# A change to a kernel

A Trainium2 kernel in Tile. Each change is traced through the code before it is run; then its result is given, and at the end why.

## The inputs

From the reference program:

~~~python
D_MODEL = 1024
BATCH = 1
SEQ = 1024
DEPTH = 2
GRID_W = 64
CTX_LEN = 256
EPS = 1e-6
LRU_WIDTH = D_MODEL
LRU_HEADS = 8
LRU_HEAD_DIM = LRU_WIDTH // LRU_HEADS
LRU_C = 8.0
CONV_W = 4
CONV_LEFT = 2
FNET_WIDTH = D_MODEL
FNET_GROUPS = 4
FNET_GROUP_DIM = FNET_WIDTH // FNET_GROUPS
EVEN_IN = 2 * (LRU_WIDTH + FNET_WIDTH)
EVEN_MIX = LRU_WIDTH + FNET_WIDTH
RET_HEADS = 4
RET_QK_DIM = D_MODEL // RET_HEADS
RET_V_DIM = 2 * D_MODEL // RET_HEADS
RET_QK = RET_HEADS * RET_QK_DIM
RET_MIX = RET_HEADS * RET_V_DIM
ODD_IN = 2 * RET_QK + 2 * RET_MIX
CHUNK = 128
ROPE_THETA = 10000.0
ROPE_FREQS = RET_QK_DIM // 4
kernel_name = 'hybrid_rglru_fourier_retention_prefix_trunk'
_drawn_inputs = setup_inputs
def setup_inputs(seed: int = 0):
    key = jax.random.key(seed)
    ks = jax.random.split(key, 21)
    n_even = (DEPTH + 1) // 2
    n_odd = DEPTH // 2
    f32 = jnp.float32
    def nrm(k, shape, scale):
        return scale * jax.random.normal(k, shape, f32)
    u = jax.random.uniform(ks[16], (n_even, 2, LRU_WIDTH), f32, 0.9, 0.999)
    a = u ** (1.0 / LRU_C)
    base_lg = jnp.log1p(-jnp.exp2(-5.0 - jnp.arange(RET_HEADS, dtype=f32)))
    return {
        'x': nrm(ks[0], (BATCH, SEQ, D_MODEL), 1.0),
        'c': nrm(ks[1], (BATCH, D_MODEL), 1.0),
        'ctx': nrm(ks[2], (BATCH, CTX_LEN, D_MODEL), 1.0),
        'c_ctx': nrm(ks[3], (D_MODEL,), 1.0),
        'mod_w': nrm(ks[4], (DEPTH, D_MODEL, 3 * D_MODEL), D_MODEL ** -0.5),
        'mod_b': nrm(ks[5], (DEPTH, 3 * D_MODEL), 0.01),
        'pre_g': 1.0 + nrm(ks[6], (DEPTH, D_MODEL), 0.02),
        'post_g': 1.0 + nrm(ks[7], (DEPTH, D_MODEL), 0.02),
        'mix_w_in': nrm(ks[8], (n_even, D_MODEL, EVEN_IN), D_MODEL ** -0.5),
        'mix_w_out': nrm(ks[9], (n_even, EVEN_MIX, D_MODEL), EVEN_MIX ** -0.5),
        'conv_w': nrm(ks[10], (n_even, CONV_W, LRU_WIDTH), CONV_W ** -0.5),
        'conv_b': nrm(ks[11], (n_even, LRU_WIDTH), 0.01),
        'lru_wa': nrm(ks[12], (n_even, 2, LRU_HEADS, LRU_HEAD_DIM, LRU_HEAD_DIM), LRU_HEAD_DIM ** -0.5),
        'lru_ba': nrm(ks[13], (n_even, 2, LRU_WIDTH), 0.01),
        'lru_wx': nrm(ks[14], (n_even, 2, LRU_HEADS, LRU_HEAD_DIM, LRU_HEAD_DIM), LRU_HEAD_DIM ** -0.5),
        'lru_bx': nrm(ks[15], (n_even, 2, LRU_WIDTH), 0.01),
        'lru_lam': jnp.log(a) - jnp.log1p(-a),
        'fnet_w': nrm(ks[17], (n_even, FNET_GROUPS, FNET_GROUP_DIM, FNET_GROUP_DIM), FNET_GROUP_DIM ** -0.5),
        'ret_w_in': nrm(ks[18], (n_odd, D_MODEL, ODD_IN), D_MODEL ** -0.5),
        'ret_w_out': nrm(ks[19], (n_odd, RET_MIX, D_MODEL), RET_MIX ** -0.5),
        'ret_log_gamma': base_lg * jnp.exp(nrm(ks[20], (n_odd, 2, RET_HEADS), 0.05)),
    }
def setup_inputs(seed=0):
    import zlib
    import numpy as np
    out = dict(_drawn_inputs(seed))
    spreads = {}
    factors = {'post_g': 2.754, 'conv_b': 4.414, 'lru_ba': 30.412, 'lru_bx': 8.0}
    for name, (base, spread) in spreads.items():
        noise = np.random.default_rng([zlib.crc32(name.encode()), seed]).standard_normal(out[name].shape)
        drawn = base * np.exp(spread * noise) if base else spread * noise
        out[name] = jnp.asarray(drawn.astype(out[name].dtype))
    for name, factor in factors.items():
        out[name] = (out[name] * factor).astype(out[name].dtype)
    return out
~~~

## The kernel

This version passes the check below. Parts that the changes do not touch are left out, as marked.

~~~python
from contextlib import ExitStack
import numpy as np
import concourse.bass as bass
import concourse.tile as tile
from concourse import mybir
F32 = mybir.dt.float32
F32R = mybir.dt.float32r
AF = mybir.ActivationFunctionType
ALU = mybir.AluOpType
AX = mybir.AxisListType
PSUM = bass.MemoryType.PSUM
DRAM = bass.MemoryType.DRAM
P = 128
D = 1024
T = 1024
TC = 256
NT = T + TC
KT = D // P
EPS = 1e-6
H = 4
NCH = T // P
CHUNKS = [(0, 256), (256, 512), (768, 512)]
def build(nc, tc, I, out, dbg=None):
    ctx = ExitStack()
    with ctx:
        _build(ctx, nc, tc, I, out, dbg or {})
def _build(ctx, nc, tc, I, out, dbg):
    def mm(o, a, b, start, stop):
        nc.tensor.matmul(o, lhsT=a, rhs=b, start=start, stop=stop)
    def low(o, x, h, eng=None):
        hh = h.bitcast(F32)
        if eng is nc.gpsimd:
            nc.gpsimd.tensor_tensor(out=o, in0=x, in1=hh, op=ALU.subtract)
        else:
            nc.vector.tensor_tensor(out=o, in0=x, in1=hh, op=ALU.subtract)
    def split(x, h, l, he="a", le="v"):
        if he == "a":
            nc.scalar.copy(h, x)
        else:
            nc.vector.tensor_copy(h, x)
        low(l, x, h, nc.gpsimd if le == "g" else None)
    def acc3(o, ah, al, bh, bl, start, stop):
        mm(o, ah, bh, start, False)
        mm(o, ah, bl, False, False)
        mm(o, al, bh, False, stop)
    def pool(name, bufs=1, side=None, space=None):
        kw = dict(name=name, bufs=bufs)
        if side:
            kw["side"] = side
        if space:
            kw["space"] = space
        if space is not DRAM:
            kw["reuse_waits"] = "tile"
        return tc.alloc_tile_pool(**kw)
    dram = pool("dram", space=DRAM)
    yb_d = dram.tile([KT, P, NT], F32, name="yb_d")
    x1_d = dram.tile([KT, P, T], F32, name="x1_d")
    qs_d = dram.tile([H, P, NCH, 384], F32, name="qs_d")
    k_d = dram.tile([H, 10, P, 256], F32, name="k_d")
    v_d = dram.tile([H, 10, P, 512], F32, name="v_d")
    g_d = dram.tile([H, P, NCH, 4, P], F32, name="g_d")
    cp = pool("const")
    ones = cp.tile([P, P], F32, name="ones")
    nc.vector.memset(ones, 1.0)
    eps_t = cp.tile([P, 1], F32, name="eps_t")
    nc.vector.memset(eps_t, EPS)
    ident = cp.tile([P, P], F32, name="ident")
    nc.scalar.dma_start(ident, I["ident"])
    sel = cp.tile([P, 2], F32, name="sel")
    nc.scalar.dma_start(sel, I["sel"])
    modb = cp.tile([P, 2, 24], F32, name="modb")
    nc.scalar.dma_start(modb, I["modb"])
    gcol = cp.tile([P, 2, 2, 8], F32, name="gcol")
    nc.scalar.dma_start(gcol, I["gcol"])
    convw = cp.tile([P, 5, 8], F32, name="convw")
    nc.scalar.dma_start(convw, I["convw"])
    lrub = cp.tile([P, 3, 2, 8], F32, name="lrub")
    nc.scalar.dma_start(lrub, I["lrub"])
    cc = cp.tile([P, 8, 2], F32, name="cc")
    nc.scalar.dma_start(cc, I["cc"])
    s32 = cp.tile([P, 8, 32], F32, name="s32")
    nc.vector.memset(s32, 0.0)
    nc.scalar.activation(s32[:, :, 0:2], cc, AF.Silu)
    gs = cp.tile([P, 2, 8, 2], F32, name="gs")
    sh = cp.tile([P, 2, 8, 2], F32, name="sh")
    gp = cp.tile([P, 2, 8, 2], F32, name="gp")
    sc1 = cp.tile([P, 2, 8], F32, name="sc1")
    nc.vector.tensor_scalar(out=sc1, in0=modb[:, :, 8:16], scalar1=1.0, scalar2=None, op0=ALU.add)
    sp8 = cp.tile([P, 2, 8], F32, name="sp8")
    sn8 = cp.tile([P, 2, 8], F32, name="sn8")
    def softplus():
        t = [cp.tile([P, 2, 8], F32, name=f"spt{i}") for i in range(5)]
        lam = lrub[:, 2]
        nc.vector.tensor_scalar(out=t[0], in0=lam, scalar1=-1.0, scalar2=None, op0=ALU.mult)
        nc.vector.tensor_tensor(out=t[1], in0=t[0], in1=lam, op=ALU.max)
        nc.scalar.activation(t[2], t[1], AF.Exp, scale=-1.0)
        nc.vector.tensor_scalar(out=t[3], in0=t[2], scalar1=2.0, scalar2=None, op0=ALU.add)
        nc.vector.reciprocal(t[1], t[3])
        nc.vector.tensor_tensor(out=t[2], in0=t[2], in1=t[1], op=ALU.mult)
        nc.vector.tensor_tensor(out=t[3], in0=t[2], in1=t[2], op=ALU.mult)
        nc.vector.tensor_scalar(out=t[4], in0=t[3], scalar1=1.0 / 19, scalar2=None, op0=ALU.mult)
        for n in (17, 15, 13, 11, 9, 7, 5, 3):
            nc.vector.scalar_tensor_tensor(out=t[4], in0=t[4], scalar=1.0 / n, in1=t[3], op0=ALU.add, op1=ALU.mult)
        nc.vector.scalar_tensor_tensor(out=t[4], in0=t[4], scalar=1.0, in1=t[2], op0=ALU.add, op1=ALU.mult)
        nc.vector.tensor_scalar(out=t[0], in0=t[0], scalar1=0.0, scalar2=None, op0=ALU.max)
        nc.vector.scalar_tensor_tensor(out=t[4], in0=t[4], scalar=2.0, in1=t[0], op0=ALU.mult, op1=ALU.add)
        nc.vector.tensor_scalar(out=sp8, in0=t[4], scalar1=8.0, scalar2=None, op0=ALU.mult)
        nc.vector.tensor_scalar(out=sn8, in0=t[4], scalar1=-8.0, scalar2=None, op0=ALU.mult)
    def mod_piece(pl, psl, src):
        raw = pl.tile([P, 8, 256], F32, tag="modw", name="modw")
        nc.sync.dma_start(raw, src)
        a = psl.tile([P, 512], F32, tag="aux", name="mod_a", bufs=4)
        for k in range(8):
            j = k % 4
            nc.tensor.matmul(a[32 * j:32 * j + 32, 0:256], lhsT=s32[:, k, :], rhs=raw[:, k, :],
                             start=(k < 4), stop=(k >= 4), tile_position=(0, 32 * j))
        r = pl.tile([P, 256], F32, tag="modr", name="modr")
        nc.vector.tensor_copy(r, a[:, 0:256])
        c4 = psl.tile([P, 512], F32, tag="aux", name="mod_c", bufs=4)
        for h in range(2):
            mm(c4[:, 2 * h:2 * h + 2], r[:, h * P:(h + 1) * P], sel, True, True)
        return c4
    def mod_pre(pl, psl, l, f):
        c4 = mod_piece(pl, psl, I["modA"][l, f])
        nc.vector.tensor_scalar(out=sh[:, l, f, :], in0=c4[:, 0:2], scalar1=modb[:, l, f:f + 1], scalar2=None, op0=ALU.add)
        nc.vector.tensor_scalar(out=gs[:, l, f, :], in0=c4[:, 2:4], scalar1=sc1[:, l, f:f + 1],
                                scalar2=gcol[:, 0, l, f:f + 1], op0=ALU.add, op1=ALU.mult)
    def mod_gate(pl, psl, l, i):
        c4 = mod_piece(pl, psl, I["modG"][l, i])
        for h in range(2):
            f = 2 * i + h
            nc.vector.tensor_scalar(out=gp[:, l, f, :], in0=c4[:, 2 * h:2 * h + 2], scalar1=modb[:, l, 16 + f:17 + f],
                                    scalar2=gcol[:, 1, l, f:f + 1], op0=ALU.add, op1=ALU.mult)
    def rstd_into(r, ss):
        nc.scalar.activation(r, ss, AF.Sqrt, bias=eps_t, scale=1.0 / D)
        nc.vector.reciprocal(r, r)
    xp = pool("xop")
    def xtile(k):
        return (xp.tile([P, NT], F32R, tag=f"xh{k}", name=f"xh{k}"), xp.tile([P, NT], F32R, tag=f"xl{k}", name=f"xl{k}"))
    wp = pool("w0", side="right")
    fc = pool("fconst")
    ps = pool("ps0", space=PSUM)
    def wtile(src, off=0):
        raw = wp.tile([P, 8, P], F32, tag="wr", name="wr", bufs=2)
        wh = wp.tile([P, 8, P], F32R, tag="wh", name="wh", bufs=2)
        wl = wp.tile([P, 8, P], F32R, tag="wl", name="wl", bufs=2)
        if off:
            with tc.high_priority(offset=off):
                nc.sync.dma_start(raw, src)
                split(raw, wh, wl)
        else:
            nc.sync.dma_start(raw, src)
            split(raw, wh, wl)
        return wh, wl
    hx = [None] * KT
    sp = pool("start")
    xr = []
    for f in range(KT):
        t = sp.tile([P, NT], F32, tag=f"xr{f}", name=f"xr{f}")
# ... lines 160 to 162 left out
    sst = [ps.tile([P, 512], F32, tag="mm", name="ss", bufs=4) for _ in CHUNKS]
    for f in range(KT):
        for i, (c0, cn) in enumerate(CHUNKS):
            sq = sp.tile([P, 512], F32, tag="sq", name="sq", bufs=3)
            nc.scalar.activation(sq[:, :cn], xr[f][:, c0:c0 + cn], AF.Square)
            mm(sst[i][:, :cn], ones, sq[:, :cn], f == 0, f == KT - 1)
    rs = sp.tile([P, NT], F32, name="rs")
    for i, (c0, cn) in enumerate(CHUNKS):
        rstd_into(rs[:, c0:c0 + cn], sst[i][:, :cn])
    for f in range(KT):
        mod_pre(sp, ps, 0, f)
        hx[f] = xtile(f)
        hh, hl = hx[f]
        for c0, cn in CHUNKS:
# ... lines 177 to 183 left out
    def proj0(n, off):
        wh, wl = wtile(I["win"][n], off)
        for c0, cn in CHUNKS:
            o = ps.tile([P, 512], F32, tag="mm", name="pj", bufs=4)
            for k in range(KT):
                hh, hl = hx[k]
                acc3(o[:, :cn], wh[:, k, :], wl[:, k, :], hh[:, c0:c0 + cn], hl[:, c0:c0 + cn], k == 0, k == KT - 1)
            yield c0, cn, o
    dft = {}
    cts = fc.tile([P, 260], F32, name="cts")
    nc.scalar.dma_start(cts, I["dftx"])
    cd = fc.tile([P, 2, 2, 256], F32, name="cd")
    nc.scalar.dma_start(cd, I["cd"])
    dh = fc.tile([P, 2, 1028], F32R, name="dh")
    dl = fc.tile([P, 2, 1028], F32R, name="dl")
    COSE, COSO, SINE, SINO = (0, 258), (258, 256), (514, 256), (770, 258)
    fp = pool("four")
    for j in range(2):
        for b in range(2):
            s = slice(b * 514, (b + 1) * 514)
            dr = fp.tile([P, 514], F32, tag="fw", name="dr", bufs=1)
            nc.scalar.dma_start(dr, I["dftc"][:, j, s])
            split(dr, dh[:, j, s], dl[:, j, s])
    for g in range(4):
        fw = fp.tile([P, 2, 256], F32, tag="fw", name="fw")
        nc.sync.dma_start(fw, I["fw"][g])
        cw = []
        for m in range(2):
            pc = ps.tile([P, 2, 256], F32, tag="aux", name="cwp", bufs=4)
# ... lines 213 to 215 left out
            f_ = fp.tile([P, 2, 256], F32, tag=f"cwf{m}", name=f"cwf{m}")
            h_ = fp.tile([P, 2, 256], F32R, tag=f"cwh{m}", name=f"cwh{m}")
            l_ = fp.tile([P, 2, 256], F32R, tag=f"cwl{m}", name=f"cwl{m}")
# ... lines 219 to 223 left out
        for ct in range(2):
            z = fp.tile([P, NT + 2], F32, tag="z", name="z", bufs=1)
# ... lines 226 to 230 left out
            s2 = fp.tile([P, 4], F32, tag="zsp", name="zsp", bufs=2)
            zz = []
            for e, op in ((0, ALU.add), (1, ALU.subtract)):
                w = fp.tile([P, 512], F32, tag=f"ze{e}", name=f"ze{e}", bufs=1)
                wc = fp.tile([P, P], F32, tag=f"zc{e}", name=f"zc{e}", bufs=2)
# ... lines 236 to 239 left out
                wh = fp.tile([P, 512], F32R, tag=f"zh{e}", name=f"zh{e}", bufs=2)
                wl = fp.tile([P, 512], F32R, tag=f"zl{e}", name=f"zl{e}", bufs=2)
# ... lines 242 to 247 left out
        A = {}
        Ac = []
        for e in range(2):
            f_, h_, l_ = cw[e]
            for par in range(2):
                pa = ps.tile([P, 2, 256], F32, tag="aux", name="pa", bufs=4)
# ... lines 254 to 258 left out
                ah = fp.tile([P, 2, 256], F32R, tag=f"ah{e}{par}", name="ah")
                al = fp.tile([P, 2, 256], F32R, tag=f"al{e}{par}", name="al")
                split(pa, ah, al)
                A[e, par] = (ah, al)
            pa = ps.tile([P, 2, 256], F32, tag="aux", name="pac", bufs=4)
            for ct in range(2):
                mm(pa[:, 0, :], zf[ct][e][0], f_[:, ct, :], ct == 0, ct == 1)
            a = fp.tile([P, 256], F32, tag=f"ac{e}", name="ac")
            nc.scalar.copy(a, pa[:, 0, :])
            Ac.append(a)
        for ct in range(2):
            cs = slice(ct * P, (ct + 1) * P)
            pn = ps.tile([P, 512], F32, tag="aux", name="pn", bufs=4)
            for k in range(2):
                mm(pn[:, 0:2], cw[0][0][:, k, cs], zsp[k][:, 0:2], k == 0, k == 1)
            nb = fp.tile([P, 4], F32, tag="nb", name="nb", bufs=2)
            nc.vector.tensor_copy(nb[:, 0:2], pn[:, 0:2])
            nc.vector.tensor_scalar(out=nb[:, 2:4], in0=pn[:, 0:2], scalar1=-1.0, scalar2=None, op0=ALU.mult)
            def dftmm(e, par, blk):
                o = ps.tile([P, 512], F32, tag="aux", name="pd", bufs=4)
                b0, bn = blk
                ah, al = A[e, par]
                for j in range(2):
                    acc3(o[:, :bn], ah[:, j, cs], al[:, j, cs], dh[:, j, b0:b0 + bn], dl[:, j, b0:b0 + bn], j == 0, j == 1)
                return o
            pe = dftmm(0, 0, COSE)
            po = dftmm(0, 1, COSO)
            spe = fp.tile([P, 258], F32, tag="spe", name="spe")
            nc.scalar.activation(spe[:, 0:258:2], pe[:, 0:258:2], AF.Identity, bias=nb[:, 0:1], scale=1.0)
            nc.scalar.activation(spe[:, 1:258:2], pe[:, 1:258:2], AF.Identity, bias=nb[:, 2:3], scale=1.0)
            u = fp.tile([P, 256], F32, tag="u", name="u")
# ... lines 290 to 294 left out
            sqe = fp.tile([P, 256], F32, tag="sqe", name="sqe")
            nc.scalar.copy(sqe, qe[:, 0:256])
            v = fp.tile([P, 256], F32, tag="v", name="v")
# ... lines 298 to 300 left out
            y = fp.tile([P, NT], F32, tag="y", name="y", bufs=2)
            L = TC
# ... lines 303 to 308 left out
            pcx = ps.tile([P, 2, 130], F32, tag="aux", name="pcx", bufs=4)
            for e in range(2):
                mm(pcx[:, e, :], Ac[e][:, cs], cts[:, e * 130:(e + 1) * 130], True, True)
            spc = fp.tile([P, 130], F32, tag="spc", name="spc")
# ... lines 313 to 316 left out
            for c0, cn, o in proj0(24 + 2 * g + ct, 120):
                s = fp.tile([P, 512], F32, tag="sgb", name="sgb", bufs=2)[:, :cn]
# ... lines 319 to 325 left out
    yap = pool("ya", side="right")
    lp = pool("lru")
    ya = []
    softplus()
    NZ = NT + 2
    ZCH = [(0, 256), (258, 512), (770, 512)]
    last_sqrt = None
    def after(ins, prev):
        if prev is not None:
            tc.add_manual_dep(ins, prev.name, mybir.DependencyInfo(mybir.DependencyClass.NoSync, mybir.DependencyReason.DATA),
                              reason="table order")
    for n in range(8):
        xa = lp.tile([P, NZ + 4], F32, tag="xa", name="xa", bufs=1)
# ... lines 339 to 341 left out
        for c0, cn, o in proj0(n, 140):
            d0 = c0 + 2 if c0 == 0 else c0 + 4
            nc.scalar.copy(xa[:, d0:d0 + cn], o[:, :cn])
        z = lp.tile([P, NZ], F32, tag="z", name="zl", bufs=1)
        nc.scalar.activation(z, xa[:, 0:NZ], AF.Identity, bias=convw[:, 4, n:n + 1], scale=convw[:, 0, n:n + 1])
# ... lines 347 to 352 left out
        zh = lp.tile([P, NZ], F32R, tag="zh", name="zlh", bufs=1)
        zl = lp.tile([P, NZ], F32R, tag="zl", name="zll", bufs=1)
        split(z, zh, zl, le="g")
        gr = lp.tile([P, 4, P], F32, tag="gr", name="gr", bufs=1)
        gh = lp.tile([P, 4, P], F32R, tag="gh", name="gh", bufs=2)
        gl = lp.tile([P, 4, P], F32R, tag="gl", name="gl", bufs=2)
        with tc.high_priority(offset=100):
            nc.sync.dma_start(gr, I["lruw"][n])
            split(gr, gh, gl)
        yt = yap.tile([P, NT], F32, tag=f"ya{n}", name=f"ya{n}")
        first_sig = []
        prev_y = {}
        steps = []
        for d in range(2):
            order = [0, 1, 2] if d == 0 else [0, 2, 1]
            for ci in order:
                steps.append((d, ci))
        rt, it, tt, at = {}, {}, {}, {}
        lastins = last_sqrt
        sigs = []
        for d, ci in steps:
            z0, cn = ZCH[ci]
            for gi, dst in ((0, rt), (1, it)):
                o = ps.tile([P, 512], F32, tag="aux", name="pg", bufs=4)
                acc3(o[:, :cn], gh[:, 2 * d + gi, :], gl[:, 2 * d + gi, :], zh[:, z0:z0 + cn], zl[:, z0:z0 + cn], True, True)
                t = lp.tile([P, 512], F32, tag=f"g{gi}", name=f"g{gi}", bufs=3)
                ins = nc.scalar.activation(t[:, :cn], o[:, :cn], AF.Sigmoid, bias=lrub[:, gi, d, n:n + 1], scale=1.0)
                sigs.append(ins)
                dst[d, ci] = t
        hprev = {}
        for d, ci in steps:
            z0, cn = ZCH[ci]
            r, i_ = rt[d, ci][:, :cn], it[d, ci][:, :cn]
            t = lp.tile([P, 512], F32, tag="tt", name="tt", bufs=2)[:, :cn]
            nc.scalar.activation(t, r, AF.Tanh, scale=sp8[:, d, n:n + 1])
            nc.scalar.activation(r, r, AF.Exp, scale=sn8[:, d, n:n + 1])
            a2 = lp.tile([P, 512], F32, tag="a2", name="a2", bufs=1)[:, :cn]
            nc.scalar.activation(a2, r, AF.Square)
            nc.vector.scalar_tensor_tensor(out=t, in0=a2, scalar=1.0, in1=t, op0=ALU.add, op1=ALU.mult)
            nc.scalar.activation(t, t, AF.Sqrt)
            nc.vector.tensor_tensor(out=i_, in0=i_, in1=z[:, z0:z0 + cn], op=ALU.mult)
            nc.vector.tensor_tensor(out=t, in0=t, in1=i_, op=ALU.mult)
            y0 = CHUNKS[ci][0]
            if d == 0:
                o = yt[:, y0:y0 + cn]
                init = 0.0 if ci == 0 else yt[:, y0 - 1:y0]
                nc.vector.tensor_tensor_scan(out=o, data0=r, data1=t, initial=init, op0=ALU.mult, op1=ALU.add)
            else:
                hb = lp.tile([P, 512], F32, tag="hb", name="hb", bufs=3)
                init = 0.0 if ci == 0 else hprev["b"]
                nc.vector.tensor_tensor_scan(out=hb[:, 0:cn][:, ::-1], data0=r[:, ::-1], data1=t[:, ::-1], initial=init,
                                             op0=ALU.mult, op1=ALU.add)
                hprev["b"] = hb[:, 0:1]
                hprev[ci] = hb
        for ci in (0, 2, 1):
            y0, cn = CHUNKS[ci]
            nc.vector.tensor_tensor(out=yt[:, y0:y0 + cn], in0=yt[:, y0:y0 + cn], in1=hprev[ci][:, :cn], op=ALU.add)
        for c0, cn, o in proj0(16 + n, 140):
            s = lp.tile([P, 512], F32, tag="sga", name="sga", bufs=2)[:, :cn]
            nc.scalar.activation(s, o[:, :cn], AF.Sigmoid)
            nc.vector.tensor_tensor(out=s, in0=o[:, :cn], in1=s, op=ALU.mult)
            nc.vector.tensor_tensor(out=yt[:, c0:c0 + cn], in0=yt[:, c0:c0 + cn], in1=s, op=ALU.mult)
        ya.append(yt)
        if "ya" in dbg:
            nc.sync.dma_start(dbg["ya"][n], yt)
    lp.release()
    ap_ = pool("acc")
    acc = [ap_.tile([P, NT], F32, tag=f"acc{f}", name=f"acc{f}") for f in range(KT)]
    ep = pool("ep")
    yx = []
    for k in range(KT):
        hh, hl = xtile(k)
        raw = ep.tile([P, NT], F32, tag="ybr", name="ybr", bufs=2)
# ... lines 426 to 428 left out
    def outproj0(f, half, xs):
        wh, wl = wtile(I["wout0"][f, half], 120)
        for c0, cn in CHUNKS:
            o = ps.tile([P, 512], F32, tag="mm", name="po", bufs=4)
            for k in range(KT):
                hh, hl = xs[k]
                acc3(o[:, :cn], wh[:, k, :], wl[:, k, :], hh[:, c0:c0 + cn], hl[:, c0:c0 + cn], k == 0, k == KT - 1)
            yield c0, cn, o
    for f in range(KT):
        for c0, cn, o in outproj0(f, 1, yx):
            nc.scalar.copy(acc[f][:, c0:c0 + cn], o[:, :cn])
    ax = []
    for k in range(KT):
        hh, hl = xtile(k)
        split(ya[k], hh, hl)
        ax.append((hh, hl))
    ssum = ep.tile([P, NT], F32, name="ssum")
    for f in range(KT):
        for c0, cn, o in outproj0(f, 0, ax):
# ... lines 448 to 451 left out
            else:
                sq = ep.tile([P, 512], F32, tag="sq", name="sq", bufs=2)[:, :cn]
# ... lines 454 to 457 left out
    yap.release()
    wp.release()
    mp = pool("modp", side="right")
    for i in range(4):
        mod_gate(mp, ps, 0, i)
    for f in range(KT):
        mod_pre(mp, ps, 1, f)
    for i in range(4):
        mod_gate(mp, ps, 1, i)
    hx = [xtile(f) for f in range(KT)]
    np_ = pool("normp")
    for ci, (c0, cn) in enumerate(CHUNKS):
        s = slice(c0, c0 + cn)
        j = 1 if ci == 0 else 0
        o = ps.tile([P, 512], F32, tag="aux", name="ssb", bufs=4)
        mm(o[:, :cn], ones, ssum[:, s], True, True)
        r = np_.tile([P, 512], F32, tag="rs", name="rs1", bufs=2)[:, :cn]
        rstd_into(r, o[:, :cn])
        o2 = ps.tile([P, 512], F32, tag="aux", name="ssb2", bufs=4)
        for f in range(KT):
            xi = np_.tile([P, 512], F32, tag="xi", name="xi", bufs=2)[:, :cn]
# ... lines 479 to 486 left out
            sq = ep.tile([P, 512], F32, tag="sq", name="sq", bufs=2)[:, :cn]
            nc.scalar.activation(sq, acc[f][:, s], AF.Square)
            mm(o2[:, :cn], ones, sq, f == 0, f == KT - 1)
        r2 = np_.tile([P, 512], F32, tag="rs", name="rs2", bufs=2)[:, :cn]
# ... lines 491 to 498 left out
    mp.release()
# ... lines 500 to 503 left out
    ps = pool("ps1", space=PSUM)
# ... lines 505 to 507 left out
    rope = rp.tile([P, 2, T], F32, name="rope")
    nc.sync.dma_start(rope, I["rope"])
    mskE = rp.tile([P, 4, P], F32, name="mskE")
    nc.sync.dma_start(mskE, I["mskE"])
    lg = lc.tile([P, 8], F32, name="lg")
    nc.sync.dma_start(lg, I["lg"].partition_broadcast(P))
    kx = lc.tile([P, 6], F32, name="kx")
    nc.sync.dma_start(kx, I["kx"])
    qx = lc.tile([P, 2, P], F32, name="qx")
    nc.sync.dma_start(qx, I["qx"])
    qd = lc.tile([P, H, 2, P], F32, name="qd")
    kd = lc.tile([P, H, 6], F32, name="kd")
    cdec = lc.tile([P, 8], F32, name="cdec")
    msk = rp.tile([P, H, P], F32, name="msk")
    for d in range(2):
        for h in range(H):
# ... lines 524 to 527 left out
            t = rp.tile([P, P], F32, tag="mt", name="mt", bufs=2)
# ... lines 529 to 534 left out
    nc.scalar.activation(cdec, lg, AF.Exp, scale=128.0)
    nc.vector.tensor_scalar(out=kd, in0=kd, scalar1=1.0 / 16, scalar2=None, op0=ALU.mult)
    def w1tile(i, off):
        raw = w1.tile([P, 8, 256], F32, tag="wr", name="wr1", bufs=2)
        wh = w1.tile([P, 8, 256], F32R, tag="wh", name="wh1", bufs=2)
        wl = w1.tile([P, 8, 256], F32R, tag="wl", name="wl1", bufs=2)
        with tc.high_priority(offset=off):
            nc.sync.dma_start(raw, I["w1"][i])
            split(raw, wh, wl)
        return wh, wl
    fp = pool("fstage")
    for h in range(H):
        qs = fp.tile([P, NCH, 384], F32, tag="qs", name="qs", bufs=1)
        kt_ = fp.tile([P, 2, T], F32, tag="kt", name="kt", bufs=1)
        for which in range(2):
            wh, wl = w1tile(h * 6 + which, 150)
            for hf in range(2):
                c0 = TC + hf * 512
                pp = []
                for m in range(2):
                    o = ps.tile([P, 512], F32, tag="mm", name="pqk", bufs=4)
# ... lines 556 to 562 left out
                tm = [fp.tile([P, 512], F32, tag=f"rt{i}", name=f"rt{i}", bufs=1) for i in range(4)]
# ... lines 564 to 576 left out
            if which == 1:
                for j in range(2):
                    o = ps.tile([P, 512], F32, tag="v", name="pkc", bufs=2)
# ... lines 580 to 583 left out
                    t = fp.tile([P, 256], F32, tag="ks", name="ks", bufs=3)
                    nc.scalar.copy(t, o[:, 0:256])
                    nc.sync.dma_start(k_d[h, j], t)
        for c in range(NCH):
            cs = slice(c * P, (c + 1) * P)
            o = ps.tile([P, 384], F32, tag="kt", name="pkt", bufs=2)
            for m in range(2):
                nc.tensor.transpose(o[:, m * P:(m + 1) * P], kt_[:, m, cs], ident)
            t = fp.tile([P, 256], F32, tag="ks", name="ks", bufs=3)
# ... lines 593 to 598 left out
        for vh in range(2):
            wh, wl = w1tile(h * 6 + 2 + vh, 150)
            for j in range(10):
                o = ps.tile([P, 512], F32, tag="v", name="pv", bufs=2)
# ... lines 603 to 606 left out
                t = fp.tile([P, 256], F32, tag="vs", name="vs", bufs=3)
                nc.scalar.copy(t, o[:, 0:256])
                nc.sync.dma_start(v_d[h, j, :, vh * 256:(vh + 1) * 256], t)
        for gh_ in range(2):
            wh, wl = w1tile(h * 6 + 4 + gh_, 150)
            for m in range(2):
                for hf in range(2):
                    c0 = TC + hf * 512
                    o = ps.tile([P, 512], F32, tag="mm", name="pgt", bufs=4)
# ... lines 616 to 619 left out
                    t = fp.tile([P, 4, P], F32, tag="gt", name="gt", bufs=3)
# ... lines 621 to 627 left out
    ps = pool("ps2", space=PSUM)
    gp_ = pool("ret")
    hacc = [gp_.tile([P, T], F32, tag=f"ha{f}", name=f"ha{f}") for f in range(KT)]
    def load_kv(h, j):
        kr = gp_.tile([P, 256], F32, tag="kr", name="kr", bufs=3)
        vr = gp_.tile([P, 512], F32, tag="vr", name="vr", bufs=3)
        nc.sync.dma_start(kr, k_d[h, j])
        nc.sync.dma_start(vr, v_d[h, j])
        vh = gp_.tile([P, 512], F32R, tag="vh", name="vh", bufs=3)
        vl = gp_.tile([P, 512], F32R, tag="vl", name="vl", bufs=3)
        split(vr, vh, vl, le="g")
        return kr, vh, vl
    def kdec(kr, col):
        kh = gp_.tile([P, 256], F32R, tag="kh", name="kh", bufs=3)
        kl = gp_.tile([P, 256], F32R, tag="kl", name="kl", bufs=3)
        nc.scalar.activation(kh, kr, AF.Copy, scale=col)
        nc.vector.scalar_tensor_tensor(out=kl, in0=kr, scalar=col, in1=kh.bitcast(F32), op0=ALU.mult, op1=ALU.subtract)
        return kh, kl
    def dstate(ks, vs, m, o, start, stop):
        acc3(o, ks[0][:, m * P:(m + 1) * P], ks[1][:, m * P:(m + 1) * P], vs[0], vs[1], start, stop)
    def outproj1(h, hf, ys):
        for f in range(KT):
            raw = gp_.tile([P, 4, P], F32, tag="wr", name="wr2", bufs=2)
            wh = gp_.tile([P, 4, P], F32R, tag="wh", name="wh2", bufs=2)
            wl = gp_.tile([P, 4, P], F32R, tag="wl", name="wl2", bufs=2)
            nc.sync.dma_start(raw, I["wout1"][h, f])
            split(raw, wh, wl)
            o = ps.tile([P, 512], F32, tag="h", name="ph", bufs=2)
# ... lines 656 to 662 left out
    for h in range(H):
        kv = [load_kv(h, j) for j in range(2)]
        sf = gp_.tile([P, 2, 512], F32, tag="sf", name="sf", bufs=2)
        sb = [None] * NCH
        sb[7] = gp_.tile([P, 2, 512], F32, tag="sb", name="sb", bufs=9)
        for d, dst in ((1, sb[7]), (0, sf)):
            ks = [kdec(kv[j][0], kd[:, h, 2 + 2 * d + j:3 + 2 * d + j]) for j in range(2)]
            for m in range(2):
                o = ps.tile([P, 512], F32, tag="ds", name="pds", bufs=3)
# ... lines 672 to 674 left out
        for c in range(7, 0, -1):
            kr, vh, vl = load_kv(h, 2 + c)
            kb = kdec(kr, kd[:, h, 1:2])
            sb[c - 1] = gp_.tile([P, 2, 512], F32, tag="sb", name="sb", bufs=9)
            for m in range(2):
                o = ps.tile([P, 512], F32, tag="ds", name="pds", bufs=3)
# ... lines 681 to 684 left out
        for c in range(NCH):
            qr = gp_.tile([P, 384], F32, tag="qr", name="qr", bufs=2)
            nc.sync.dma_start(qr, qs_d[h, :, c, :])
            gt = gp_.tile([P, 4, P], F32, tag="gt", name="gt2", bufs=2)
# ... lines 689 to 691 left out
            sch = gp_.tile([P, P], F32R, tag="sch", name="sch", bufs=2)
            scl = gp_.tile([P, P], F32R, tag="scl", name="scl", bufs=2)
            split(qr[:, 256:384], sch, scl)
            o = ps.tile([P, 512], F32, tag="o", name="po", bufs=2)
            acc3(o, sch, scl, vh, vl, True, False)
            for d, st in ((0, sf), (1, sb[c])):
                q = gp_.tile([P, 2, P], F32, tag="qf", name="qf", bufs=2)
                qh = gp_.tile([P, 2, P], F32R, tag="qh", name="qh", bufs=2)
                ql = gp_.tile([P, 2, P], F32R, tag="ql", name="ql", bufs=2)
# ... lines 701 to 703 left out
                for m in range(2):
                    sth = gp_.tile([P, 512], F32R, tag=f"sh{d}{m}", name="sth", bufs=1)
                    stl = gp_.tile([P, 512], F32R, tag=f"sl{d}{m}", name="stl", bufs=1)
                    split(st[:, m, :], sth, stl, le="g" if d else "v")
                    acc3(o, qh[:, m, :], ql[:, m, :], sth, stl, False, d == 1 and m == 1)
            if "o" in dbg:
                od = gp_.tile([P, 512], F32, tag="od", name="od", bufs=1)
                nc.vector.tensor_copy(od, o)
                nc.sync.dma_start(dbg["o"][h, c], od)
            if c < 7:
                kf = kdec(kr, kd[:, h, 0:1])
                sf2 = gp_.tile([P, 2, 512], F32, tag="sf", name="sf", bufs=2)
                for m in range(2):
                    po = ps.tile([P, 512], F32, tag="ds", name="pds", bufs=3)
# ... lines 718 to 721 left out
            st6 = gp_.tile([P, 6], F32, tag="st6", name="st6", bufs=3)
            mv = gp_.tile([P, 4], F32, tag="mv", name="mv", bufs=3)
# ... lines 724 to 728 left out
            hn = gp_.tile([P, 512], F32, tag="hn", name="hn", bufs=2)
            nc.scalar.activation(hn, o, AF.Identity, bias=mv[:, 3:4], scale=mv[:, 2:3])
            pt = ps.tile([P, 4, P], F32, tag="t", name="pt", bufs=1)
            for m in range(4):
                nc.tensor.transpose(pt[:, m, :], hn[:, m * P:(m + 1) * P], ident)
            yf = gp_.tile([P, 4, P], F32, tag="yf", name="yf", bufs=1)
            nc.vector.tensor_tensor(out=yf, in0=pt, in1=gt, op=ALU.mult)
            if c % 4 == 0:
                ys = (gp_.tile([P, 4, 512], F32R, tag="yh", name="yh", bufs=2), gp_.tile([P, 4, 512], F32R, tag="yl", name="yl", bufs=2))
# ... lines 738 to 741 left out
    for hf in range(2):
        s = slice(hf * 512, (hf + 1) * 512)
        o = ps.tile([P, 512], F32, tag="o", name="ssb3", bufs=2)
        ss = gp_.tile([P, 512], F32, tag="sb", name="fss", bufs=9)
        for f in range(KT):
            if f == 0:
                nc.scalar.activation(ss, hacc[f][:, s], AF.Square)
            else:
                sq = gp_.tile([P, 512], F32, tag="vr", name="fsq", bufs=3)
# ... lines 751 to 753 left out
        r = gp_.tile([P, 512], F32, tag="sb", name="fr", bufs=9)
        rstd_into(r, o)
        for f in range(KT):
            xi = gp_.tile([P, 512], F32, tag="hn", name="fxi", bufs=2)
# ... lines 758 to 767 left out
def _consts():
# ... lines 769 to 771 left out
    sel = np.zeros((P, 2), f32)
# ... lines 773 to 779 left out
    def tw(s, n, fn):
        a = (s[..., None] * np.arange(n)) % T
        return (fn(2 * np.pi * a / T) / 32).astype(f32)
# ... lines 783 to 790 left out
    col = np.tile(np.arange(64, dtype=f32), 16)
# ... lines 792 to 798 left out
def _layout(x, c, ctx, c_ctx, mod_w, mod_b, pre_g, post_g, mix_w_in, mix_w_out, conv_w, conv_b,
# ... lines 800 to 805 left out
    m = mod_w.reshape(2, KT, P, 3, KT, P)
    a["modA"] = m[:, :, :, 0:2].transpose(0, 4, 2, 1, 3, 5).reshape(2, KT, P, KT, 256)
    a["modG"] = m[:, :, :, 2].reshape(2, KT, P, 4, 256).transpose(0, 3, 2, 1, 4)
# ... lines 809 to 826 left out
def kernel(**inputs):
# ... lines 828 to 830 left out
    arrays, I = {}, {}
    given = _layout(**{k: np.asarray(v) for k, v in inputs.items()})
    given.update(_consts())
    for name, v in given.items():
        v = np.ascontiguousarray(v)
        arrays[f"in_{name}"] = v
        I[name] = nc.dram_tensor(f"in_{name}", v.shape, mybir.dt.from_np(v.dtype), kind="ExternalInput").ap()
    out = nc.dram_tensor("out", (P, KT, T), F32, kind="ExternalOutput").ap()
# ... lines 839 to 844 left out
~~~

## The check

Each version is built for the chip and then run in the instruction-level simulator with its race detector on. The run must end, and the outputs must be finite and agree with the reference within bounds. A version can fail by a data race, a semaphore race, a deadlock, NaN or inf, wrong values, a read of memory that it has not written, or a refusal by the build. The simulator fills memory that was never written with NaN and refuses most reads of bytes that still belong to an earlier tile. Tile gives a tile its slot at its first write; tiles of one tag take their slots in the order in which the code first writes them, while other ready work may be reordered; a deadlock over slots is found when the kernel is built. The race detector takes semaphore waits and drains, with what follows from them, as order. Queue order serves between TensorE's matmuls and transposes, except in the row-tile case below; on another engine it does not order a compute instruction's write after an earlier compute instruction's read, whatever the distance. It also counts as data races, when nothing orders them, two engines on one PSUM bank and 32-partition quadrant, reads included; two matmuls from different row tiles of one tiling mode into one bank and quadrant; and two Pool instructions in which different Q7 cores both read or both write the same 16 partitions, the cores being counted from each operand's start partition. A wait on an engine's compute instruction covers its earlier compute instructions. Most reads of SBUF or PSUM bytes last written under another tensor's name are refused, padding included.

## Change 1, to the kernel above

~~~diff
--- before.py
+++ after.py
@@ -19,6 +19,7 @@
 EPS = 1e-6
 H = 4
 NCH = T // P
+WRB = 3
 CHUNKS = [(0, 256), (256, 512), (768, 512)]
 def build(nc, tc, I, out, dbg=None):
     ctx = ExitStack()
@@ -53,6 +54,7 @@
             kw["reuse_waits"] = "tile"
         return tc.alloc_tile_pool(**kw)
     dram = pool("dram", space=DRAM)
+    ya_d = dram.tile([KT, P, NT], F32, name="ya_d")
     yb_d = dram.tile([KT, P, NT], F32, name="yb_d")
     x1_d = dram.tile([KT, P, T], F32, name="x1_d")
     qs_d = dram.tile([H, P, NCH, 384], F32, name="qs_d")
@@ -106,30 +108,25 @@
         nc.vector.scalar_tensor_tensor(out=t[4], in0=t[4], scalar=2.0, in1=t[0], op0=ALU.mult, op1=ALU.add)
         nc.vector.tensor_scalar(out=sp8, in0=t[4], scalar1=8.0, scalar2=None, op0=ALU.mult)
         nc.vector.tensor_scalar(out=sn8, in0=t[4], scalar1=-8.0, scalar2=None, op0=ALU.mult)
-    def mod_piece(pl, psl, src):
-        raw = pl.tile([P, 8, 256], F32, tag="modw", name="modw")
-        nc.sync.dma_start(raw, src)
-        a = psl.tile([P, 512], F32, tag="aux", name="mod_a", bufs=4)
+    def mod_cols(l, part, f):
+        raw = wp.tile([P, 8, P], F32, tag="wr", name="modw", bufs=WRB)
+        nc.sync.dma_start(raw, I["modw"][l, part * 8 + f])
+        a = ps.tile([P, 512], F32, tag="aux", name="mod_a", bufs=4)
         for k in range(8):
             j = k % 4
-            nc.tensor.matmul(a[32 * j:32 * j + 32, 0:256], lhsT=s32[:, k, :], rhs=raw[:, k, :],
+            nc.tensor.matmul(a[32 * j:32 * j + 32, 0:P], lhsT=s32[:, k, :], rhs=raw[:, k, :],
                              start=(k < 4), stop=(k >= 4), tile_position=(0, 32 * j))
-        r = pl.tile([P, 256], F32, tag="modr", name="modr")
-        nc.vector.tensor_copy(r, a[:, 0:256])
-        c4 = psl.tile([P, 512], F32, tag="aux", name="mod_c", bufs=4)
-        for h in range(2):
-            mm(c4[:, 2 * h:2 * h + 2], r[:, h * P:(h + 1) * P], sel, True, True)
-        return c4
-    def mod_pre(pl, psl, l, f):
-        c4 = mod_piece(pl, psl, I["modA"][l, f])
-        nc.vector.tensor_scalar(out=sh[:, l, f, :], in0=c4[:, 0:2], scalar1=modb[:, l, f:f + 1], scalar2=None, op0=ALU.add)
-        nc.vector.tensor_scalar(out=gs[:, l, f, :], in0=c4[:, 2:4], scalar1=sc1[:, l, f:f + 1],
-                                scalar2=gcol[:, 0, l, f:f + 1], op0=ALU.add, op1=ALU.mult)
-    def mod_gate(pl, psl, l, i):
-        c4 = mod_piece(pl, psl, I["modG"][l, i])
-        for h in range(2):
-            f = 2 * i + h
-            nc.vector.tensor_scalar(out=gp[:, l, f, :], in0=c4[:, 2 * h:2 * h + 2], scalar1=modb[:, l, 16 + f:17 + f],
+        r = wp.tile([P, P], F32, tag="modr", name="modr", bufs=2)
+        nc.vector.tensor_copy(r, a[:, 0:P])
+        c = ps.tile([P, 512], F32, tag="aux", name="mod_c", bufs=4)
+        mm(c[:, 0:2], r, sel, True, True)
+        if part == 0:
+            nc.vector.tensor_scalar(out=sh[:, l, f, :], in0=c[:, 0:2], scalar1=modb[:, l, f:f + 1], scalar2=None, op0=ALU.add)
+        elif part == 1:
+            nc.vector.tensor_scalar(out=gs[:, l, f, :], in0=c[:, 0:2], scalar1=sc1[:, l, f:f + 1],
+                                    scalar2=gcol[:, 0, l, f:f + 1], op0=ALU.add, op1=ALU.mult)
+        else:
+            nc.vector.tensor_scalar(out=gp[:, l, f, :], in0=c[:, 0:2], scalar1=modb[:, l, 16 + f:17 + f],
                                     scalar2=gcol[:, 1, l, f:f + 1], op0=ALU.add, op1=ALU.mult)
     def rstd_into(r, ss):
         nc.scalar.activation(r, ss, AF.Sqrt, bias=eps_t, scale=1.0 / D)
@@ -141,7 +138,7 @@
     fc = pool("fconst")
     ps = pool("ps0", space=PSUM)
     def wtile(src, off=0):
-        raw = wp.tile([P, 8, P], F32, tag="wr", name="wr", bufs=2)
+        raw = wp.tile([P, 8, P], F32, tag="wr", name="wr", bufs=WRB)
         wh = wp.tile([P, 8, P], F32R, tag="wh", name="wh", bufs=2)
         wl = wp.tile([P, 8, P], F32R, tag="wl", name="wl", bufs=2)
         if off:
@@ -170,7 +167,8 @@
     for i, (c0, cn) in enumerate(CHUNKS):
         rstd_into(rs[:, c0:c0 + cn], sst[i][:, :cn])
     for f in range(KT):
-        mod_pre(sp, ps, 0, f)
+        mod_cols(0, 0, f)
+        mod_cols(0, 1, f)
         hx[f] = xtile(f)
         hh, hl = hx[f]
         for c0, cn in CHUNKS:
@@ -204,6 +202,7 @@
             dr = fp.tile([P, 514], F32, tag="fw", name="dr", bufs=1)
             nc.scalar.dma_start(dr, I["dftc"][:, j, s])
             split(dr, dh[:, j, s], dl[:, j, s])
+    rest = [(0, 2, f) for f in range(KT)] + [(1, p, f) for p in range(3) for f in range(KT)]
     for g in range(4):
         fw = fp.tile([P, 2, 256], F32, tag="fw", name="fw")
         nc.sync.dma_start(fw, I["fw"][g])
@@ -228,6 +227,8 @@
             for c0, cn, o in proj0(8 + 2 * g + ct, 120):
                 d0 = T + 1 if c0 == 0 else c0 - TC
                 nc.scalar.copy(z[:, d0:d0 + cn], o[:, :cn])
+            for _ in range(2):
+                mod_cols(*rest.pop(0))
             s2 = fp.tile([P, 4], F32, tag="zsp", name="zsp", bufs=2)
             zz = []
             for e, op in ((0, ALU.add), (1, ALU.subtract)):
@@ -298,7 +299,7 @@
             nc.vector.tensor_tensor(out=v, in0=sqe, in1=qo[:, 0:256], op=ALU.add)
             x = sqe
             nc.vector.tensor_tensor(out=x, in0=sqe, in1=qo[:, 0:256], op=ALU.subtract)
-            y = fp.tile([P, NT], F32, tag="y", name="y", bufs=2)
+            y = fp.tile([P, NT], F32, tag="y", name="y", bufs=1)
             L = TC
             nc.vector.tensor_tensor(out=y[:, L:L + 256], in0=u, in1=v, op=ALU.subtract)
             nc.vector.tensor_tensor(out=y[:, L + 1023:L + 768:-1], in0=u[:, 1:], in1=v[:, 1:], op=ALU.add)
@@ -323,18 +324,22 @@
         nc.sync.dma_start(dbg["yb"], yb_d)
     fp.release()
     fc.release()
-    yap = pool("ya", side="right")
     lp = pool("lru")
-    ya = []
     softplus()
     NZ = NT + 2
     ZCH = [(0, 256), (258, 512), (770, 512)]
-    last_sqrt = None
-    def after(ins, prev):
-        if prev is not None:
-            tc.add_manual_dep(ins, prev.name, mybir.DependencyInfo(mybir.DependencyClass.NoSync, mybir.DependencyReason.DATA),
+    tab = [None]
+    def intab(ins):
+        if tab[0] is not None:
+            tc.add_manual_dep(ins.ins, tab[0].ins.name, mybir.DependencyInfo(mybir.DependencyClass.NoSync, mybir.DependencyReason.DATA),
                               reason="table order")
+        tab[0] = ins
     for n in range(8):
+        sga = lp.tile([P, NT], F32, tag="sga", name="sga", bufs=2)
+        for c0, cn, o in proj0(16 + n, 140):
+            s = sga[:, c0:c0 + cn]
+            intab(nc.scalar.activation(s, o[:, :cn], AF.Sigmoid))
+            nc.vector.tensor_tensor(out=s, in0=o[:, :cn], in1=s, op=ALU.mult)
         xa = lp.tile([P, NZ + 4], F32, tag="xa", name="xa", bufs=1)
         nc.gpsimd.memset(xa[:, 0:2], 0.0)
         nc.gpsimd.memset(xa[:, 258:260], 0.0)
@@ -343,7 +348,8 @@
             d0 = c0 + 2 if c0 == 0 else c0 + 4
             nc.scalar.copy(xa[:, d0:d0 + cn], o[:, :cn])
         z = lp.tile([P, NZ], F32, tag="z", name="zl", bufs=1)
-        nc.scalar.activation(z, xa[:, 0:NZ], AF.Identity, bias=convw[:, 4, n:n + 1], scale=convw[:, 0, n:n + 1])
+        nc.vector.tensor_scalar(out=z, in0=xa[:, 0:NZ], scalar1=convw[:, 0, n:n + 1], scalar2=convw[:, 4, n:n + 1],
+                                op0=ALU.mult, op1=ALU.add)
         for tap in range(1, 4):
             nc.vector.scalar_tensor_tensor(out=z, in0=xa[:, tap:tap + NZ], scalar=convw[:, tap, n:n + 1], in1=z,
                                            op0=ALU.mult, op1=ALU.add)
@@ -352,69 +358,46 @@
             nc.sync.dma_start(dbg["z"][n, :, 256:], z[:, 258:])
         zh = lp.tile([P, NZ], F32R, tag="zh", name="zlh", bufs=1)
         zl = lp.tile([P, NZ], F32R, tag="zl", name="zll", bufs=1)
-        split(z, zh, zl, le="g")
+        split(z, zh, zl, he="v", le="g")
         gr = lp.tile([P, 4, P], F32, tag="gr", name="gr", bufs=1)
         gh = lp.tile([P, 4, P], F32R, tag="gh", name="gh", bufs=2)
         gl = lp.tile([P, 4, P], F32R, tag="gl", name="gl", bufs=2)
         with tc.high_priority(offset=100):
             nc.sync.dma_start(gr, I["lruw"][n])
-            split(gr, gh, gl)
-        yt = yap.tile([P, NT], F32, tag=f"ya{n}", name=f"ya{n}")
-        first_sig = []
-        prev_y = {}
-        steps = []
+            split(gr, gh, gl, he="v")
+        for _ in range(2):
+            mod_cols(*rest.pop(0))
+        r = [lp.tile([P, NT], F32, tag=f"r{d}", name=f"r{d}", bufs=1) for d in range(2)]
+        b = [lp.tile([P, NT], F32, tag=f"b{d}", name=f"b{d}", bufs=1) for d in range(2)]
+        t = [lp.tile([P, NT], F32, tag=f"t{d}", name=f"t{d}", bufs=1) for d in range(2)]
         for d in range(2):
-            order = [0, 1, 2] if d == 0 else [0, 2, 1]
-            for ci in order:
-                steps.append((d, ci))
-        rt, it, tt, at = {}, {}, {}, {}
-        lastins = last_sqrt
-        sigs = []
-        for d, ci in steps:
-            z0, cn = ZCH[ci]
-            for gi, dst in ((0, rt), (1, it)):
-                o = ps.tile([P, 512], F32, tag="aux", name="pg", bufs=4)
-                acc3(o[:, :cn], gh[:, 2 * d + gi, :], gl[:, 2 * d + gi, :], zh[:, z0:z0 + cn], zl[:, z0:z0 + cn], True, True)
-                t = lp.tile([P, 512], F32, tag=f"g{gi}", name=f"g{gi}", bufs=3)
-                ins = nc.scalar.activation(t[:, :cn], o[:, :cn], AF.Sigmoid, bias=lrub[:, gi, d, n:n + 1], scale=1.0)
-                sigs.append(ins)
-                dst[d, ci] = t
-        hprev = {}
-        for d, ci in steps:
-            z0, cn = ZCH[ci]
-            r, i_ = rt[d, ci][:, :cn], it[d, ci][:, :cn]
-            t = lp.tile([P, 512], F32, tag="tt", name="tt", bufs=2)[:, :cn]
-            nc.scalar.activation(t, r, AF.Tanh, scale=sp8[:, d, n:n + 1])
-            nc.scalar.activation(r, r, AF.Exp, scale=sn8[:, d, n:n + 1])
-            a2 = lp.tile([P, 512], F32, tag="a2", name="a2", bufs=1)[:, :cn]
-            nc.scalar.activation(a2, r, AF.Square)
-            nc.vector.scalar_tensor_tensor(out=t, in0=a2, scalar=1.0, in1=t, op0=ALU.add, op1=ALU.mult)
-            nc.scalar.activation(t, t, AF.Sqrt)
-            nc.vector.tensor_tensor(out=i_, in0=i_, in1=z[:, z0:z0 + cn], op=ALU.mult)
-            nc.vector.tensor_tensor(out=t, in0=t, in1=i_, op=ALU.mult)
-            y0 = CHUNKS[ci][0]
-            if d == 0:
-                o = yt[:, y0:y0 + cn]
-                init = 0.0 if ci == 0 else yt[:, y0 - 1:y0]
-                nc.vector.tensor_tensor_scan(out=o, data0=r, data1=t, initial=init, op0=ALU.mult, op1=ALU.add)
-            else:
-                hb = lp.tile([P, 512], F32, tag="hb", name="hb", bufs=3)
-                init = 0.0 if ci == 0 else hprev["b"]
-                nc.vector.tensor_tensor_scan(out=hb[:, 0:cn][:, ::-1], data0=r[:, ::-1], data1=t[:, ::-1], initial=init,
-                                             op0=ALU.mult, op1=ALU.add)
-                hprev["b"] = hb[:, 0:1]
-                hprev[ci] = hb
-        for ci in (0, 2, 1):
-            y0, cn = CHUNKS[ci]
-            nc.vector.tensor_tensor(out=yt[:, y0:y0 + cn], in0=yt[:, y0:y0 + cn], in1=hprev[ci][:, :cn], op=ALU.add)
-        for c0, cn, o in proj0(16 + n, 140):
-            s = lp.tile([P, 512], F32, tag="sga", name="sga", bufs=2)[:, :cn]
-            nc.scalar.activation(s, o[:, :cn], AF.Sigmoid)
-            nc.vector.tensor_tensor(out=s, in0=o[:, :cn], in1=s, op=ALU.mult)
-            nc.vector.tensor_tensor(out=yt[:, c0:c0 + cn], in0=yt[:, c0:c0 + cn], in1=s, op=ALU.mult)
-        ya.append(yt)
-        if "ya" in dbg:
-            nc.sync.dma_start(dbg["ya"][n], yt)
+            for gi, dst in ((0, r[d]), (1, b[d])):
+                for (z0, cn), (c0, _) in zip(ZCH, CHUNKS):
+                    o = ps.tile([P, 512], F32, tag="aux", name="pg", bufs=4)
+                    acc3(o[:, :cn], gh[:, 2 * d + gi, :], gl[:, 2 * d + gi, :], zh[:, z0:z0 + cn], zl[:, z0:z0 + cn], True, True)
+                    intab(nc.scalar.activation(dst[:, c0:c0 + cn], o[:, :cn], AF.Sigmoid, bias=lrub[:, gi, d, n:n + 1], scale=1.0))
+            nc.vector.tensor_tensor(out=b[d][:, 0:TC], in0=b[d][:, 0:TC], in1=z[:, 0:TC], op=ALU.mult)
+            nc.vector.tensor_tensor(out=b[d][:, TC:], in0=b[d][:, TC:], in1=z[:, TC + 2:], op=ALU.mult)
+        for d in range(2):
+            intab(nc.scalar.activation(t[d], r[d], AF.Tanh, scale=sp8[:, d, n:n + 1]))
+        for d in range(2):
+            intab(nc.scalar.activation(r[d], r[d], AF.Exp, scale=sn8[:, d, n:n + 1]))
+            a2 = lp.tile([P, NT], F32, tag="a2", name="a2", bufs=1)
+            nc.scalar.activation(a2, r[d], AF.Square)
+            nc.vector.scalar_tensor_tensor(out=t[d], in0=a2, scalar=1.0, in1=t[d], op0=ALU.add, op1=ALU.mult)
+        for d in range(2):
+            intab(nc.scalar.activation(t[d], t[d], AF.Sqrt))
+            nc.vector.tensor_tensor(out=b[d], in0=b[d], in1=t[d], op=ALU.mult)
+        nc.vector.tensor_tensor_scan(out=t[0], data0=r[0], data1=b[0], initial=0.0, op0=ALU.mult, op1=ALU.add)
+        nc.vector.tensor_tensor_scan(out=t[1][:, 0:TC][:, ::-1], data0=r[1][:, 0:TC][:, ::-1], data1=b[1][:, 0:TC][:, ::-1],
+                                     initial=0.0, op0=ALU.mult, op1=ALU.add)
+        nc.vector.tensor_tensor_scan(out=t[1][:, TC:][:, ::-1], data0=r[1][:, TC:][:, ::-1], data1=b[1][:, TC:][:, ::-1],
+                                     initial=t[1][:, 0:1], op0=ALU.mult, op1=ALU.add)
+        nc.vector.tensor_tensor(out=t[0], in0=t[0], in1=t[1], op=ALU.add)
+        nc.vector.tensor_tensor(out=sga, in0=t[0], in1=sga, op=ALU.mult)
+        nc.sync.dma_start(ya_d[n], sga)
+    if "ya" in dbg:
+        nc.sync.dma_start(dbg["ya"], ya_d)
     lp.release()
     ap_ = pool("acc")
     acc = [ap_.tile([P, NT], F32, tag=f"acc{f}", name=f"acc{f}") for f in range(KT)]
@@ -422,7 +405,7 @@
     yx = []
     for k in range(KT):
         hh, hl = xtile(k)
-        raw = ep.tile([P, NT], F32, tag="ybr", name="ybr", bufs=2)
+        raw = ep.tile([P, NT], F32, tag="ybr", name="ybr", bufs=3)
         nc.sync.dma_start(raw, yb_d[k])
         split(raw, hh, hl)
         yx.append((hh, hl))
@@ -440,7 +423,9 @@
     ax = []
     for k in range(KT):
         hh, hl = xtile(k)
-        split(ya[k], hh, hl)
+        raw = ep.tile([P, NT], F32, tag="ybr", name="yar", bufs=3)
+        nc.sync.dma_start(raw, ya_d[k])
+        split(raw, hh, hl)
         ax.append((hh, hl))
     ssum = ep.tile([P, NT], F32, name="ssum")
     for f in range(KT):
@@ -455,15 +440,7 @@
                 nc.vector.tensor_tensor(out=ssum[:, s], in0=ssum[:, s], in1=sq, op=ALU.add)
         if "y0" in dbg:
             nc.sync.dma_start(dbg["y0"][f], acc[f])
-    yap.release()
     wp.release()
-    mp = pool("modp", side="right")
-    for i in range(4):
-        mod_gate(mp, ps, 0, i)
-    for f in range(KT):
-        mod_pre(mp, ps, 1, f)
-    for i in range(4):
-        mod_gate(mp, ps, 1, i)
     hx = [xtile(f) for f in range(KT)]
     np_ = pool("normp")
     for ci, (c0, cn) in enumerate(CHUNKS):
@@ -496,7 +473,6 @@
             nc.scalar.activation(a, a, AF.Identity, bias=sh[:, 1, f, j:j + 1], scale=gs[:, 1, f, j:j + 1])
             nc.vector.tensor_copy(hh[:, s], a)
             low(hl[:, s], a, hh[:, s], nc.gpsimd)
-    mp.release()
     np_.release()
     ep.release()
     ap_.release()
@@ -803,9 +779,7 @@
     a["xT"] = x[0].T.reshape(KT, P, T).transpose(1, 0, 2)
     a["cT"] = ctx[0].T.reshape(KT, P, TC).transpose(1, 0, 2)
     a["cc"] = np.stack([c[0].reshape(KT, P).T, c_ctx.reshape(KT, P).T], axis=2)
-    m = mod_w.reshape(2, KT, P, 3, KT, P)
-    a["modA"] = m[:, :, :, 0:2].transpose(0, 4, 2, 1, 3, 5).reshape(2, KT, P, KT, 256)
-    a["modG"] = m[:, :, :, 2].reshape(2, KT, P, 4, 256).transpose(0, 3, 2, 1, 4)
+    a["modw"] = mod_w.reshape(2, KT, P, 24, P).transpose(0, 3, 2, 1, 4)
     a["modb"] = mod_b.reshape(2, 24, P).transpose(2, 0, 1)
     a["gcol"] = np.stack([pre_g, post_g]).reshape(2, 2, KT, P).transpose(3, 0, 1, 2)
     a["win"] = mix_w_in[0].reshape(KT, P, 32, P).transpose(2, 1, 0, 3)
~~~

### Trace

**Step 1. Hunks in order.**
- `WRB = 3`: a module constant. `ya_d` is a new DRAM tile [8, 128, 1280].
- `mod_piece`, `mod_pre` and `mod_gate` become `mod_cols`. It uses `wp` tags `wr` (3 slots, shared with `wtile`) and `modr` (2 slots), and two `aux` PSUM tiles per call.
- `wtile`: `wr` goes from 2 to 3 slots.
- Start loop: `mod_cols(0,0,f)` and `mod_cols(0,1,f)`.
- Fourier part: the list `rest`, two calls per `ct`, and `y` with 1 slot.
- LRU part: `yap` is gone and `intab` chains ScalarE instructions. The gate projection moves to the front, the first conv tap and two splits move to VectorE, and tiles of width 1280 replace the 512 chunks. Results go to `ya_d`.
- Output part: `ybr` gets 3 slots and `ya` is reloaded from DRAM. `yap`, `mp` and their calls go.
- `_layout`: `modw` replaces `modA` and `modG`.

**Step 2. Does `modw` hold the right block?** `mod_w.reshape(2, KT, P, 24, P).transpose(0, 3, 2, 1, 4)` gives [l, block, p, k, column]. Index `part * 8 + f` selects columns (part·8+f)·128 onward, shape [128, 8, 128], the shape of `raw`. For part 1, f=3 this is block 11, which is what the old split into 3 × 8 × 128 gives. Biases match: `modb[:, l, f]` for shift, `sc1` (1 + blocks 8..15) for scale, `16 + f` for gate. Whether a left-out line of `_layout` still uses `m` is not visible.

**Step 3. PSUM in `mod_cols`.** k=0..3 start quadrants 0..3, and k=4..7 accumulate onto the same quadrants, columns 0:128. Each `start` clears only its bank and its own quadrant, as the Trainium skill's PSUM page states. All row positions are 0, so no two row tiles meet. `tensor_copy(r, a[:, 0:P])` reads only written columns. `mm(c[:, 0:2], r, sel, True, True)` has K=128, M=128, N=2, and only `c[:, 0:2]` is read. Every byte has a writer.

**Step 4. Are all modulation columns produced in time?** `rest` has 8 + 24 = 32 entries. The Fourier loop pops 4·2·2 = 16: all of (0,2,·), then (1,0,·). The LRU loop pops 8·2 = 16: (1,1,·) and (1,2,·). The last pop at n=7 takes entries 30 and 31, leaving none short. The normalisation stage comes later in the code, so `gp`, `sh` and `gs` are written before it. `ps` and `wp` in the closure are still `ps0` and `w0` at each call, and `wp.release()` follows the last one.

**Step 5. Can shared slots lock?** `wr` tiles take their 3 slots in code order. A `modw` tile needs only its DMA and eight matmuls, and frees without any later tile. The two `aux` tiles of a call are held one after the other, with 4 slots; no caller holds four `aux` tiles there, since the Fourier calls come before `pa` and the LRU calls before the gates. `y` with one slot waits for the previous store, which needs nothing from the next `ct`. No cycle forms.

**Step 6. `intab` direction.** The edge goes from the new instruction to the previous one's name, the direction of `add_manual_dep(from_inst, to_inst.name, ...)`. Could the chain close a loop? Its order is code order: sga sigmoids, 12 gate sigmoids, tanh, tanh, exp, exp, sqrt, sqrt, then the next n. Data and slot edges also point backward in code, high-priority weight splits included. No loop arises.

**Step 7. Could a NoSync edge stand in for a needed wait?** Adjacent chain pairs: last sigmoid (`b[1]`) to tanh (`r[0]`, `t[0]`); tanh d=1 to exp d=0; exp d=0 to exp d=1; exp d=1 to sqrt of `t[0]`. None shares bytes. Exp overwrites `r[0]` after tanh d=0 read it, and the traced dependency remains. The next iteration's sigmoid writes the other `sga` slot. The suspicion finds no pair.

**Step 8. Conv input.** `xa` copies fill 2:258, 260:772 and 772:1284; memsets fill 0:2 and 258:260. The third memset is left out and unchanged. `tensor_scalar` has `[P,1]` fp32 scalars with mult then add, the same formula as the Identity activation. Splitting with `he="v"` writes F32R by VectorE, a legal SBUF copy; `low` still reads the written `zh`.

**Step 9. Gates by hand.** Chunks (0,256), (258,512), (770,512) of `zh` land at 0, 256, 768 of `r` and `b`, covering 0:1280. `b[:, TC:]` is 1024 wide and `z[:, 258:1282]` is also 1024. The products then follow the old formula: t = tanh, r = exp, t = (r²+1)·t, sqrt, b = b·z·t.

**Step 10. Scans.** Forward over 1280 equals the three chained chunks. Backward: the context 255..0 starts from 0, then 1279..256 starts from `t[1][:, 0:1]`, which the first backward scan wrote. The old order 0, 2, 1 passed the same states. The second scan writes 256:1280 and does not touch column 0. The preceding `b[1]` multiply reads `t[1]` before the scan overwrites it, an overlap Tile tracks.

**Step 11. The round trip.** `sga` is fully written by three sigmoids, multiplied in place, then stored to `ya_d[n]`. n=0 and n=2 share a slot; the sigmoid of n=2 waits for the store of n=0. The reload `raw <- ya_d[k]` reads what n=k stored, through a tile whose accesses are traced as for `yb_d`. For the `ybr` tag, tiles 0..7 are `yb` and 8..15 `ya`, each freed by its split. `ax` splits wait for the last matmul on `yx`, whose weights do not depend on `ybr`.

**Step 12. Space.** Fourier: +4096 (`wr`) + 1024 (`modr`) − 5120 (`y`) = 0. LRU: `yap` frees 40960, while `lp` grows from about 59 KB to about 77 KB, so the sum falls. Start drops `modw` and `modr` from `sp`. The output stage gains 5120 for `ybr` and loses `yap`. Nothing exceeds the old peak.

**Step 13. Weighing.** No fault was found. The riskiest new access is the in-place chain on `r[d]` and `t[d]` under NoSync edges, closed by the traced dependencies, which remain. Next is the `ya_d` reload, closed by `nc.sync.dma_start(ya_d[n], sga)` for every n. The remaining doubt is the left-out `_layout` lines and the builder's treatment of `ins.ins`. The forecast is that the version passes.

Verdict before the run: it passes the check (chance of passing: 84 in 100).

### Result

The version passed the check.

## Why change 1 passed

A near version read memory that it had not written, or went out of bounds:

~~~text
RuntimeError: Attempt to read data for sbuf tensor gs_88 (id: 16) accessed memory that's uninitialized
~~~

From that version to this one:

~~~diff
--- before.py
+++ after.py
@@ -366,4 +366,6 @@
             nc.sync.dma_start(gr, I["lruw"][n])
             split(gr, gh, gl, he="v")
+        for _ in range(2):
+            mod_cols(*rest.pop(0))
         r = [lp.tile([P, NT], F32, tag=f"r{d}", name=f"r{d}", bufs=1) for d in range(2)]
         b = [lp.tile([P, NT], F32, tag=f"b{d}", name=f"b{d}", bufs=1) for d in range(2)]
~~~

The change scatters the modulation columns that `mp` used to compute in one place. `rest` holds 8 + 24 = 32 entries, and each must be popped before its column is read. The Fourier loop pops 4 · 2 · 2 = 16: all of (0, 2, f) and (1, 0, f). The LRU loop's `mod_cols(*rest.pop(0))` pops 8 · 2 = 16 more: (1, 1, f), which write `gs[:, 1, f, :]`, and (1, 2, f), which write `gp[:, 1, f, :]`. The list ends exactly empty, before the normalisation.

The near version lacks only those two lines in the LRU loop. Its second half of `rest` stays unpopped, so layer 1 of `gs` and of `gp` is never written, while `sh[:, 1]` is. The message names `gs_88`. The likely reader is `nc.scalar.activation(a, a, AF.Identity, bias=sh[:, 1, f, j:j + 1], scale=gs[:, 1, f, j:j + 1])`, whose bias is written and whose scale is not.

The deciding rule, that most reads of never-written memory are refused, comes from the check and the message. The counts come from the code.

On a chip. No chip run of this version is shown, and a pass in the simulator leaves that open.

The trace in hindsight. Step 4 decided it: 32 entries, 16 popped in the Fourier loop and 16 in the LRU loop, with the last two at n=7. The near run confirms that the second 16 are needed. Step 13 ranks the `intab` chain and the `ya_d` reload as the riskiest accesses and leaves this count out, although step 4 had closed it. Step 2 leaves open whether an unprinted `_layout` line uses `m`, and step 8 rests on an unprinted third memset; the pass settles both for this build, and also the doubt about `ins.ins`.

To carry over. When one block of precomputation is spread over several loops through a shared work list, add up the pops over all loops and match each entry to the first read of the slice it writes, layer by layer.
